# A change to a kernel

A Trainium2 kernel in raw Bass. Each change is traced through the code before it is run; then its result is given, and at the end why.

## The inputs

From the reference program:

~~~python
D_MODEL = 1024
BATCH = 1
SEQ = 256
DEPTH = 2
HEAD_DIM = 64
A_HEADS = 8
B_HEADS = 4
C_HEADS = 4
A_WIDTH = A_HEADS * HEAD_DIM
B_WIDTH = B_HEADS * HEAD_DIM
C_WIDTH = C_HEADS * HEAD_DIM
MIX_WIDTH = A_WIDTH + B_WIDTH + C_WIDTH
MOBA_BLOCK = 256
MOBA_TOPK = 3
MOBA_QCHUNK = 128
RET_CHUNK = 256
MLSTM_CHUNK = 128
PAD_MULT = 256
CONV_K = 4
RMS_EPS = 1e-6
HEAD_NORM_EPS = 1e-5
ROPE_BASE = 10000.0
SPLIT_SIZES = [A_WIDTH] * 4 + [B_WIDTH] * 4 + [C_WIDTH] * 5 + [C_HEADS, C_HEADS]
N_IN = sum(SPLIT_SIZES)
DEPTH_2 = 1
GRID_W = 64
D_MIX = D_MODEL
N_Q_HEADS = 8
N_KV_HEADS = 2
GQA_GROUP = N_Q_HEADS // N_KV_HEADS
ATTN_W = N_Q_HEADS * HEAD_DIM
KV_W = N_KV_HEADS * HEAD_DIM
LRU_W = D_MIX - ATTN_W
LRU_BLOCKS = 8
LRU_BW = LRU_W // LRU_BLOCKS
LRU_C = 8.0
CONV_W = 4
CONV_PAD_L = 2
ROPE_THETA = 10000.0
ROPE_HALF = HEAD_DIM // 2
Q_BLOCK = 128
N_EXPERTS = 32
TOP_K = 4
D_FF = D_MODEL
SWIGLU_ALPHA = 1.702
SWIGLU_LIMIT = 7.0
MOE_BLOCK = 256
NORM_EPS = 1e-5
def setup_inputs(seed=0):
    out = dict(first_inputs(seed))
    for name, value in second_inputs(seed + 1).items():
        if name != "x":
            out[name + "_2"] = value
    return out
def setup_inputs(seed=0):
    import zlib
    import numpy as np
    out = dict(_drawn_inputs(seed))
    spreads = {}
    factors = {'b_gate_2': 8.0, 'b_up_2': 24.172, 'b_down_2': 8.0}
    for name, (base, spread) in spreads.items():
        noise = np.random.default_rng([zlib.crc32(name.encode()), seed]).standard_normal(out[name].shape)
        drawn = base * np.exp(spread * noise) if base else spread * noise
        out[name] = __import__('jax').numpy.asarray(drawn.astype(out[name].dtype))
    for name, factor in factors.items():
        out[name] = (out[name] * factor).astype(out[name].dtype)
    return out
~~~

## The kernel

This version passes the check below. Parts that the changes do not touch are left out, as marked.

~~~python
from contextlib import ExitStack
import numpy as np
import concourse.bass as bass
from concourse import mybir
F32 = mybir.dt.float32
I32 = mybir.dt.int32
U32 = mybir.dt.uint32
ALU = mybir.AluOpType
ACT = mybir.ActivationFunctionType
AX = mybir.AxisListType.X
P = 128
D = 1024
S = 256
TC = S // P
KC = D // P
HD = 64
DEPTH = 2
A_HEADS, B_HEADS, C_HEADS = 8, 4, 4
# ... lines 19 to 21 left out
E = 32
TOPK = 4
T = 32
Q = P // T
QD = D // Q
# ... lines 27 to 31 left out
SCALE = HD ** -0.5
# ... lines 33 to 40 left out
TR_L, PJ_L, SC_L = 16, 18, 27
ARG_L, RES_L, POW_L = 8, 10, 4
OUT_L = 4
PJ_0, OUT_0 = 5, 2
# ... lines 45 to 49 left out
MAX_BLOCKS = 64
PACK_DOWNS, PACK_COUNT = 64, 512
TABLE = MAX_BLOCKS + S // T
# ... lines 53 to 67 left out
        at = inward // 2 if inward % 2 == 0 else pairs - 1 - inward // 2
# ... lines 69 to 71 left out
def shape_constants():
# ... lines 73 to 107 left out
    t["slot_iota"] = np.tile(np.arange(T, dtype=f), (P, Q))
    t["iota64"] = np.tile(np.arange(TABLE, dtype=f), (P, 1))
# ... lines 110 to 117 left out
    at, pos = {}, 0
    for k, v in t.items():
        at[k] = (pos, v.shape[1])
        pos += v.shape[1]
    return np.concatenate([v.astype(f) for v in t.values()], 1), at
def build(nc, ins, out):
    consts_at = ins["consts_at"]
    ctx = ExitStack()
    with ctx:
        def sb(name, shape, dt=F32):
            return ctx.enter_context(nc.sbuf_tensor(name, shape, dt))
        def sem(name):
            return ctx.enter_context(nc.semaphore(name))
# ... lines 131 to 136 left out
        const = sb("const", [P, ins["consts"].shape[1]])
        def K(name):
            a, n = consts_at[name]
            return const[:, a:a + n]
        ident, ones = K("ident"), K("ones")
# ... lines 142 to 144 left out
        xn = sb("xn", [P, TC, D])
        hT = before(1, 0, (KC, S))
# ... lines 147 to 151 left out
        roww = sb("roww", [P, D])
        qkw = sb("qkw", [P, 2, HD])
        brout = sb("brout", [P, E])
        small = sb("small", [P, 256])
        wr = sb("wr", [P, KC, E])
        mem1 = sb("mem1", [P, 8 * S])
# ... lines 158 to 162 left out
        vC = sb("vC", [P, TC, C_HEADS, HD + 1])
# ... lines 164 to 184 left out
        free_at = consts_at["swap"][0]
# ... lines 186 to 208 left out
        top_at = sb("top_at", [P, TC, 8], U32)
# ... lines 210 to 213 left out
        at = [0]
        def piece(*shape):
            n = int(np.prod(shape))
            a = mem2[:, at[0]:at[0] + n]
            at[0] += n
            return a if len(shape) == 1 else a.rearrange("p (c n) -> p c n", c=shape[0])
        logits, mask, expL, gates = (piece(TC, E) for _ in range(4))
        top, top_atf, place = piece(TC, 8), piece(TC, 8), piece(TC, E)
        negL, rsum = piece(TC), piece(TC)
        nblk, ncum, packed_high, packed_low = (piece(E) for _ in range(4))
        slot_at, slot_gate = piece(TC, TABLE), piece(TC, TABLE)
# ... lines 225 to 230 stand in the diff
        gates_down = const[2 * E:3 * E, free_at + D:free_at + D + S]
        xs_sb, xT, hT_sb, y_sb = (mem1[:, QD * i:QD * (i + 1)] for i in range(4))
        h_sb, g_sb = (mem1[0:2 * T, 512 * i:512 * (i + 1)] for i in (2, 3))
        hT_all = x_mem[:, SLOT:SLOT + HIDDEN * QD]
        u_sb, tanh_g = (const[0:2 * T, free_at + D + 512 * i:free_at + D + 512 * (i + 1)] for i in range(2))
# ... lines 236 to 242 stand in the diff
        spread, at_spot, earlier = (in_use[0:E, 128 + E * i:128 + E * (i + 1)] for i in range(3, 6))
        over_of = in_use[0:2 * E, 128 + 6 * E:128 + 6 * E + S // T]
        key_col, rank, spot = (in_use[0:2 * E, 128 + 6 * E + S // T + i:129 + 6 * E + S // T + i] for i in range(3))
        weight_slot = [ring[:, n, :] for n in range(8)] + [x_mem5[:, 0:SLOT]]
        assert len(weight_slot) == RING
        bank = [ctx.enter_context(nc.psum_tensor(f"bank{i}", [P, 512], F32)) for i in range(8)]
        PJ, TR, SC = bank[0:4], bank[4:6], bank[6:8]
        LB = [bank[6], bank[7], bank[5], bank[4]]
        OUT = [bank[2], bank[3], bank[6], bank[7]]
        GB, UB, YB, XGB = bank[0], bank[1], bank[4], bank[5]
        HTB, XTB = YB[:, 0:QD], YB[:, QD:2 * QD]
        LAST_HTB = GB[:, 0:QD]
        x_in, consts_in = [sem(f"x_in{c}") for c in range(TC)], sem("consts_in")
        rows_in = sem("rows_in")
        ident_in = sem("ident_in")
        params_in, roww_in = sem("params_in"), sem("roww_in")
        w_in_slot = [sem(f"w_in_slot{i}") for i in range(SLOTS + 2)]
        expert_in = [sem(f"expert_in{i}") for i in range(RING)]
        half_used, down_used = sem("half_used"), sem("down_used")
        banks_clear = sem("banks_clear")
        load_begun = sem("load_begun")
        x_ready, xh_ready, sq_ready = sem("x_ready"), sem("xh_ready"), sem("sq_ready")
        xn_ready = sem("xn_ready")
        xw_ready = sem("xw_ready")
        tr_ready, tr_used = sem("tr_ready"), sem("tr_used")
        pj_ready, pj_used = sem("pj_ready"), sem("pj_used")
        sc_ready, sc_used = sem("sc_ready"), sem("sc_used")
        out_ready = sem("out_ready")
        act_arg, act_res = sem("act_arg"), sem("act_res")
        pow_arg, pow_res = sem("pow_arg"), sem("pow_res")
        probs_ready = sem("probs_ready")
        decay_ready, decay_squared = sem("decay_ready"), sem("decay_squared")
        qkC_ready, rotB_ready = sem("qkC_ready"), sem("rotB_ready")
        yC_ready, yB_ready = sem("yC_ready"), sem("yB_ready")
        fills = sem("fills")
        dve_step = sem("dve_step")
        xc_ready, lru_w_in, lru_w_zero = sem("xc_ready"), sem("lru_w_in"), sem("lru_w_zero")
        qk_ready, lru_ready, y2_ready = sem("qk_ready"), sem("lru_ready"), sem("y2_ready")
        bias_in, bdown_in, wr_in = sem("bias_in"), sem("bdown_in"), sem("wr_in")
        mask_ready, gates_ready, count_ready = sem("mask_ready"), sem("gates_ready"), sem("count_ready")
# ... lines 283 to 288 stand in the diff
               "selg", "gt", "gt_out", "bsel", "bias", "out", "weighted")}
        class Steps:
            def __init__(self, eng, s, base=0):
                self.eng, self.s, self.base, self.n = eng, s, base, 0
            def go(self, i):
                i.then_inc(self.s, 1)
                self.n += 1
            def wait(self):
                self.eng.wait_ge(self.s, self.base + self.n)
            def do(self, i):
                self.go(i)
                self.wait()
# ... lines 301 to 324 left out
        def _(sp):
            sp.dma_start(x[:, 0, :], ins["x"][0, 0:P, :]).then_inc(x_in[0], 16)
            sp.dma_start(const[:, 0:2 * P], ins["consts"][:, 0:2 * P]).then_inc(ident_in, 16)
            def load(slot, dst, src):
                sp.dma_start(dst, src).then_inc(w_in_slot[slot], 16)
# ... lines 330 to 332 left out
            def slot_free(turn, l):
                if turn >= SLOTS:
                    sp.wait_ge(pj_ready, l * PJ_L + (PJ_0 + 2 * (turn - SLOTS + 1)))
                elif turn in (3, 4):
                    sp.wait_ge(out_ready, l * OUT_L + (OUT_0 - 4 + turn))
                else:
                    sp.wait_ge(pj_ready, l * PJ_L + [1, 3, 5, 0, 0, 1][turn])
                sp.sem_inc(load_begun, 1)
            for l in range(DEPTH):
                w_in, w_out = ins["w_in"][l], ins["w_out"][l]
                for turn in range(LAYER_TURNS - 1):
# ... lines 344 to 348 left out
                    if l == 0 and turn == 2:
                        sp.dma_start(const[:, 2 * P:], ins["consts"][:, 2 * P:]).then_inc(consts_in, 16)
                    if l == 0 and turn == 3:
                        for dst, src in param_loads:
                            sp.dma_start(dst, src).then_inc(params_in, 16)
# ... lines 354 to 361 left out
            def load_turn(e, at, n):
                name, h = (GATE_UP_LOADS + DOWN_LOADS)[at]
                src = ins[name][0, e, 512 * h:512 * (h + 1), :]
                sp.dma_start(weight_slot[n % RING], src.rearrange("a (p c) n -> p (a c n)", p=P)).then_inc(expert_in[n % RING], 16)
# ... lines 366 to 371 left out
                return (e + 1, at) if at < 4 else (e, at)
            def free_before_experts(n):
                if n < 4:
                    sp.wait_ge(pj_ready, PJ_0 + DEPTH * PJ_L + [4, 4, 6, 16][n])
                elif n < 6:
                    sp.wait_ge(out_ready, OUT_0 + OUT_L * DEPTH + n)
# ... lines 378 to 384 stand in the diff
            for n in range(RING):
                free_before_experts(n)
                sp.sem_inc(load_begun, 1)
                e, at = load_of(n)
                load_turn(slice(e, e + 1), at, n)
            def reload(one, first_n, turns):
                through, expert = {}, {}
                for n in range(first_n, first_n + turns):
# ... lines 393 to 395 left out
                    if at < 2:
                        sp.wait_ge(half_used, through[e])
                    elif at < 4:
                        sp.wait_ge(ex["g"], through[e])
                    elif at == 4:
                        sp.wait_ge(down_used, through[e])
                    else:
                        sp.wait_ge(ex["y"], through[e] + 1)
                    sp.sem_inc(load_begun, 1)
# ... lines 405 to 414 left out
            sp.wait_ge(count_ready, 5)
# ... lines 416 to 419 left out
            for h in range(2):
                part = slice(512 * h, 512 * (h + 1))
                sp.wait_ge(xn_ready, 2 * DEPTH + 3 + h + 1)
                sp.dma_start(out[0, P:2 * P, part], xn[:, 1, part]).then_inc(out_done, 16)
            sp.wait_ge(out_done, 16 * 3)
        @block.gpsimd
        def _(pool):
            def load(dst, src, s):
                pool.dma_start(dst, src).then_inc(s, 16)
            pool.memset(vC[:, :, :, HD:HD + 1], 1.0).then_inc(fills, 1)
# ... lines 430 to 434 left out
            def power(at, n):
                pow_count[0] += 1
                pool.wait_ge(pow_arg, pow_count[0])
                pool.tensor_tensor(small[:, 32 + at:32 + at + n], small[:, at:at + n], minus_half[:, 0:n],
                                   ALU.pow).then_inc(pow_res, 1)
# ... lines 440 to 451 left out
            pool.wait_ge(x_ready, 2 * DEPTH + 4)
            load(roww[:, :], ins["norm2_g_2"][0].partition_broadcast(P), roww_in)
            power2(20)
            pool.wait_ge(y2_ready, 2)
            load(bias[0:E, :], ins["b_gate_2"][0], bias_in)
            load(bias[E:2 * E, :], ins["b_up_2"][0], bias_in)
# ... lines 458 to 463 stand in the diff
                at = pool.value_load(hid_at[0:1, bass.ds(j + 1, 1)], min_val=0, max_val=(HIDDEN - 1) * QD)
                pool.wait_ge(ex["ht_out"], j + 3)
                pool.wait_ge(ex["y"], j + 1)
                pool.tensor_copy(hT_sb, hT_all[:, bass.ds(at, QD)]).then_inc(ex["hs"], 1)
            pool.wait_ge(count_ready, 5)
# ... lines 469 to 473 left out
        def _(act):
# ... lines 475 to 484 left out
            for l in range(DEPTH):
# ... lines 486 to 502 left out
                for c in range(TC):
# ... lines 504 to 509 left out
                    half_square(x, c, 1, xn, 64).then_inc(sq_ready, 1)
# ... lines 511 to 569 left out
            for c in range(TC):
# ... lines 571 to 577 left out
                half_square(xn, c, 1, unread[1], 68).then_inc(sq_ready, 1)
# ... lines 579 to 585 left out
            A(lam(1), lam(0), ACT.Exp).then_inc(act_res, 1)
# ... lines 587 to 599 left out
            for d in range(2):
                for g in range(2):
                    for h in range(2):
                        b = unit2(6 + 4 * d + 2 * g + h)
                        for j in range(2):
                            c = 2 * h + j
                            i = A(gate[d][g][:, c, :], b[:, S * j:S * (j + 1)], ACT.Tanh, scale=0.5,
                                  bias=half_b[:, 8 * g + 4 * d + c:8 * g + 4 * d + c + 1])
# ... lines 608 to 613 left out
            def exponentials(pair):
                act.wait_ge(act_arg, DEPTH * ARG_L + SCORES_ARG[pair])
                for j in range(2):
                    for c in range(TC):
                        n = 2 * j + c
                        i = A(p2[:, 2 * (pair % 2) + j, S * c:S * (c + 1)], score_banks(pair)[j][:, S * c:S * (c + 1)], ACT.Exp,
                              scale=SCALE, bias=neg2[:, 4 * (pair % 2) + n:4 * (pair % 2) + n + 1],
                              accum_out=sum2[:, 4 * (pair % 2) + n:4 * (pair % 2) + n + 1])
                i.then_inc(act_res, 1)
            for d in range(2):
                arg2()
                A(decay2[d][:, :, :], gate[d][0][:, :, :], ACT.Exp).then_inc(decay_ready, 1)
# ... lines 626 to 634 left out
            decay_square(1)
            exponentials(3)
            for d in range(2):
                act.wait_ge(act_arg, DEPTH * ARG_L + ONE_MINUS_ARG[d])
                A(gate[d][0][:, :, :], gate[d][0][:, :, :], ACT.Sqrt, scale=-1.0).then_inc(act_res, 1)
            for n, (dst, src) in enumerate(((sqA, ao), (sqL, gate[0][0]))):
# ... lines 641 to 658 stand in the diff
            act.wait_ge(count_ready, 5)
            def turned_hidden(j, src=HTB):
                at = act.value_load(hid_at[0:1, bass.ds(j, 1)], min_val=0, max_val=(HIDDEN - 1) * QD)
# ... lines 662 to 669 stand in the diff
                act.wait_ge(ex["ht"], j + 1)
                A(xT, XTB, ACT.Copy).then_inc(ex["xt_out"], 1)
                turned_hidden(j)
                act.wait_ge(ex["gc"], j + 1)
                A(tanh_g, g_sb, ACT.Tanh, scale=SWIGLU_ALPHA / 2).then_inc(ex["eg"], 1)
            blocks = act.value_load(n_total[0:1, 0:1], min_val=E, max_val=MAX_BLOCKS - 1)
# ... lines 676 to 678 left out
            unread = ring[:, 0, 0:2 * D].rearrange("p (n d) -> p n d", n=4)
# ... lines 680 to 686 left out
            act.wait_ge(pow_res, DEPTH * POW_L + 6)
# ... lines 688 to 692 left out
            act.dma_start(out[0, 0:P, :], xn[:, 0, :]).then_inc(out_done, 16)
        @block.tensor
        def _(pe):
            mm = nc.tensor.matmul
# ... lines 697 to 711 left out
            def causal_scores(b, stationary, moving, r):
                mm(b[:, 0:S], stationary[r:r + HD, 0:P], moving[r:r + HD, :], start=True, stop=True)
                return mm(b[:, S:CAUSAL], stationary[r:r + HD, P:S], moving[r:r + HD, P:S], start=True, stop=True,
                          skip_group_check=True)
            pe.sem_inc(pj_ready, PJ_0)
            pe.sem_inc(out_ready, OUT_0)
# ... lines 718 to 720 left out
            tp(TR[1][:, 0:n], rows[0:n, :], ident[0:n, 0:n]).then_inc(tr_ready, 1)
            def turn_chunk(banks, c):
                for n in range(2):
# ... lines 724 to 726 left out
                    i.then_inc(tr_ready, 1)
            for l in range(DEPTH):
# ... lines 729 to 732 left out
                def tr(u):
                    pe.wait_ge(tr_used, l * TR_L + max(u, 1))
# ... lines 735 to 757 left out
                def a_turn(pair):
                    pe.wait_ge(probs_ready, l * 4 + (pair + 1))
                    for h in (2 * pair, 2 * pair + 1):
# ... lines 761 to 763 left out
                        i.then_inc(tr_ready, 1)
                def a_out(pair):
                    b = sc([14, 17, 24, 25][pair])
                    pe.wait_ge(tr_used, l * TR_L + [9, 11, 13, 16][pair])
# ... lines 768 to 774 left out
                pe.wait_ge(xn_ready, 2 * l + 1)
                turn_chunk(tr, 0)
                pe.wait_ge(tr_used, l * TR_L + 3)
# ... lines 778 to 781 left out
                pe.wait_ge(xn_ready, 2 * l + 2)
                turn_chunk(tr, 1)
                project(pj(0), w, 0, n, range(4, KC)).then_inc(pj_ready, 1)
                pe.wait_ge(tr_used, l * TR_L + 5)
# ... lines 786 to 820 left out
                for c in range(TC):
                    b = sc(8 + c)
                    for h in range(C_HEADS):
                        o = b[:, (HD + 1) * h:(HD + 1) * (h + 1)]
                        lhs = [wC[:, h, 0:P]] if c == 0 else [wC[:, h, P:S], wC[:, h, S:CAUSAL]]
                        for s, w in enumerate(lhs):
                            i = mm(o, w, vC[:, s, h, :], start=(s == 0), stop=(s == len(lhs) - 1),
                                   skip_group_check=True)
# ... lines 829 to 841 left out
                for c in range(2):
                    b = sc(18 + c)
                    for j in range(2):
                        i = mm(b[:, S * j:S * (j + 1)], K("swap"), rawB[:, 2 * c + j, :], start=True, stop=True,
                               skip_group_check=True)
# ... lines 847 to 873 left out
                for c in range(TC):
                    for h in range(B_HEADS):
                        o = b[:, 256 * c + HD * h:256 * c + HD * (h + 1)]
                        lhs = [sB[:, h, 0:P]] if c == 0 else [sB[:, h, P:S], sB[:, h, S:CAUSAL]]
                        for s, w in enumerate(lhs):
                            i = mm(o, w, vgB[:, s, HD * h:HD * (h + 1)], start=(s == 0), stop=(s == len(lhs) - 1),
                                   skip_group_check=True)
# ... lines 881 to 904 left out
            tr_n = [2 + DEPTH * TR_L]
            def tr2(u=0):
                pe.wait_ge(tr_used, tr_n[0] - 1)
                tr_n[0] += 1
                return TR[tr_n[0] % 2]
# ... lines 910 to 921 left out
            pe.wait_ge(xn_ready, 2 * DEPTH + 1)
            turn_chunk(tr2, 0)
            pe.wait_ge(tr_used, tr_n[0])
# ... lines 925 to 928 left out
            pe.wait_ge(xn_ready, 2 * DEPTH + 2)
            turn_chunk(tr2, 1)
            project(pj2(0), w, 0, n, range(4, KC)).then_inc(pj_ready, 1)
            pe.wait_ge(tr_used, tr_n[0])
# ... lines 933 to 957 left out
            for chunks in ((4,), (0, 1), (2, 3)):
# ... lines 959 to 962 left out
                i.then_inc(tr_ready, 1)
            pe.wait_ge(tr_used, tr_n[0])
# ... lines 965 to 967 left out
            def turn2(pair):
                pe.wait_ge(probs_ready, DEPTH * 4 + pair + 1)
                for j in range(2):
# ... lines 971 to 975 left out
                    i.then_inc(tr_ready, 1)
            def out2(pair):
                pe.wait_ge(tr_used, tr_n[0])
# ... lines 979 to 984 left out
                i.then_inc(tr_ready, 1)
            w = [slot_cols(4, 512), slot_cols(5, 512)]
            def attn_rows(ks, first, chunks=range(TC)):
                pe.wait_ge(y2_ready, 1 if first else 2)
# ... lines 989 to 1009 left out
            attn_rows((1, 3), False).then_inc(out_ready, 1)
            def lru_rows(n):
# ... lines 1012 to 1014 left out
                i.then_inc(out_ready, 1)
            sums = tr2()
            assert sums is LB[3]
            def square_sums(s, sq):
                pe.wait_ge(act_res, DEPTH * RES_L + SQUARE_RES[s])
                for c in range(TC):
                    for k in range(LC):
                        i = mm(sums[:, 2 * s + c:2 * s + c + 1], sq[:, k, P * c:P * (c + 1)], ones[:, 0:1], start=(k == 0),
                               stop=(k == LC - 1), skip_group_check=True)
                return i
            square_sums(0, sqA)
            pe.wait_ge(lru_ready, 1)
            lru_rows(0)
            square_sums(1, sqL).then_inc(tr_ready, 1)
            lru_rows(1)
# ... lines 1030 to 1036 stand in the diff
            def pairs_of(a):
                return a.rearrange("s (p c) -> s p c", c=2)
            def gather(dst):
                for c in range(TC):
                    for q in range(Q):
                        i = mm(pairs_of(dst[quarter[q], 0:QD]), sel[:, c, :], contracted(xn[:, c, :], q), start=(c == 0),
                               stop=(c == TC - 1), skip_group_check=True)
                return i
# ... lines 1045 to 1066 left out
            def biases():
                for q in range(Q):
                    of = slice(E * (q // 2), E * (q // 2 + 1))
                    i = mm(gate_up_bank(q), bsel[of, :], bias[of, 512 * (q % 2):512 * (q % 2 + 1)], start=True, stop=False,
                           skip_group_check=True)
                i.then_inc(ex["bias"], 1)
            def add_up(turn):
                for q in range(Q):
                    c = (q + turn) % 2
                    half = slice(QD * (q % 2), QD * (q % 2 + 1))
                    i = mm(OUT[2 * c + q // 2][:, half], gT[quarter[q], P * c:P * (c + 1)], y_sb[quarter[q], :],
                           start=False, stop=False, skip_group_check=True)
                return i
            def turn_rows(c):
                pe.wait_ge(x_ready, 2 * DEPTH + 5 + c)
                for n in range(2):
                    if c:
# ... lines 1084 to 1110 stand in the diff
            counts, totals = PJ[0], PJ[1]
            mm(counts[:, 0:E], before, mask[:, 0, :], start=True, stop=True)
            mm(counts[:, E:2 * E], ones, mask[:, 0, :], start=True, stop=False, skip_group_check=True)
            mm(counts[:, E:2 * E], before, mask[:, 1, :], start=False, stop=True, skip_group_check=True).then_inc(out_ready, 1)
            mm(totals[:, 0:E], ones, mask[:, 0, :], start=True, stop=False, skip_group_check=True)
            mm(totals[:, 0:E], ones, mask[:, 1, :], start=False, stop=True, skip_group_check=True)
            for m in range(2):
                for c in range(TC):
# ... lines 1119 to 1131 stand in the diff
            pe.wait_ge(ex["xs_out"], 1)
            turn_tokens2(UB, xs_sb).then_inc(ex["xt"], 1)
            pe.wait_ge(first_ready, 1)
            pe.wait_ge(earlier_ready, 1)
            b = tr2()
            for m in range(2):
                i = mm(b[E * m:E * (m + 1), 0:1], earlier, blocks_of[0:E, :], start=True, stop=True, skip_group_check=True)
            i.then_inc(tr_ready, 1)
            b = tr2()
# ... lines 1141 to 1144 left out
            mm(b[0:1, S + E:S + 2 * E], K("expert_no")[0:E, :], at_spot, start=True, stop=True,
               skip_group_check=True).then_inc(tr_ready, 1)
# ... lines 1147 to 1151 left out
            b = tr2()
            for n, src in enumerate((placeT, gatesT)):
                for c in range(TC):
                    o = TABLE * (2 * n + c)
                    i = mm(b[:, o:o + TABLE], src[:, P * c:P * (c + 1)], of_expert[0:E, :], start=True, stop=True,
                           skip_group_check=True)
            i.then_inc(tr_ready, 1)
# ... lines 1159 to 1165 stand in the diff
                return i
            def gate_up(downs, j, weights):
                pe.wait_ge(ex["xt_out"], j + 1)
                gate_up_product(weights(0), weights(1), 0, range(4)).then_inc(half_used, 1)
                pe.wait_ge(ex["sel"], j + 2)
                pe.wait_ge(ex["gt_out"], downs + 1)
                gather(XGB).then_inc(ex["xs"], 1)
                gate_up_product(weights(2), weights(3), 1, range(4)).then_inc(ex["g"], 1)
                pe.wait_ge(ex["y_out"], downs + 1)
                pe.wait_ge(ex["xs_out"], j + 2)
# ... lines 1176 to 1182 left out
                pe.sem_inc(banks_clear, 1)
                biases()
            def down(last, j, weights):
                pe.wait_ge(ex["selg"], j * TC + TC)
                pe.wait_ge(ex["xs_out"], last + 1)
                pe.wait_ge(ex["gt_out"], j + 1)
# ... lines 1189 to 1191 left out
                pe.wait_ge(ex["y_out"], j + 1)
                pe.sem_inc(banks_clear, 1)
# ... lines 1194 to 1206 left out
            def gate_up_then_down(e, one, at, rounds):
# ... lines 1208 to 1212 left out
                first = before_e + downs
# ... lines 1214 to 1229 left out
            pe.sem_inc(banks_clear, 1)
# ... lines 1231 to 1242 left out
            pe.wait_ge(ex["bias"], blocks + 1)
# ... lines 1244 to 1246 left out
            pe.sem_inc(banks_clear, 1)
# ... lines 1248 to 1250 left out
            pe.wait_ge(ex["y_out"], blocks + 1)
            pe.wait_ge(ex["gt_out"], blocks + 1)
# ... lines 1253 to 1256 left out
        def _(v):
            tt, ts, stt = v.tensor_tensor, v.tensor_scalar, v.scalar_tensor_tensor
            def bc(a, n):
                return a.unsqueeze(2).to_broadcast([a.shape[0], a.shape[1], n])
            for c in range(TC):
                v.wait_ge(x_in[c], 16)
                v.sem_inc(x_ready, 1)
            st = Steps(v, dve_step)
            n_sq, n_pow, n_tr = [0], [0], [1]
            def powered(i):
                i.then_inc(pow_arg, 1)
                n_pow[0] += 1
                v.wait_ge(pow_res, n_pow[0])
            def tr2():
                n_tr[0] += 1
                v.wait_ge(tr_ready, n_tr[0])
                return TR[n_tr[0] % 2]
            def tr2_done(i):
                i.then_inc(tr_used, 1)
            def mean_square(c):
                n_sq[0] += 1
                v.wait_ge(sq_ready, n_sq[0])
                stt(out=small[:, c:c + 1], in0=small[:, 64 + 2 * c:65 + 2 * c], scalar=RMS_EPS,
                    in1=small[:, 65 + 2 * c:66 + 2 * c], op0=ALU.add, op1=ALU.add).then_inc(pow_arg, 1)
            def normalised(c):
                n_pow[0] += 1
                v.wait_ge(pow_res, n_pow[0])
# ... lines 1284 to 1300 left out
            for l in range(DEPTH):
# ... lines 1302 to 1393 left out
                tri = K("tri").unsqueeze(1).unsqueeze(1).to_broadcast([P, C_HEADS, 2, P])
# ... lines 1395 to 1613 left out
            v.wait_ge(pow_res, n_pow[0])
# ... lines 1615 to 1646 left out
            def weighted(src, key, chunks, first, ready):
                for n, c in enumerate(chunks):
                    i = ts(yT[:, first + c, :], src[:, c, :], col(key, c), None, ALU.mult)
                    i.then_inc(ready, 1) if n == len(chunks) - 1 else st.go(i)
            def maxima2(pair):
# ... lines 1652 to 1656 left out
                st.wait()
# ... lines 1658 to 1688 left out
            v.wait_ge(tr_used, n_tr[0])
# ... lines 1690 to 1705 left out
            v.sem_inc(tr_used, 1)
# ... lines 1707 to 1711 left out
            st.wait()
# ... lines 1713 to 1718 left out
            v.sem_inc(tr_used, 1)
            def add_rows(bank, n, at, last=False):
                c, part = n // 2, slice(512 * (n % 2), 512 * (n % 2 + 1))
                i = stt(out=x[:, c, part], in0=bank[:, :], scalar=small[:, at + c:at + c + 1], in1=x[:, c, part], op0=ALU.mult,
                        op1=ALU.add)
                i.then_inc(x_ready, 1) if last else st.go(i)
            for c in range(TC):
                for n in (2 * c, 2 * c + 1):
                    v.wait_ge(out_ready, OUT_0 + OUT_L * DEPTH + 1)
                    add_rows(PJ[n], n, 32)
                st.wait()
                for n in (2 * c, 2 * c + 1):
                    v.wait_ge(out_ready, OUT_0 + OUT_L * DEPTH + 2 + n)
# ... lines 1732 to 1767 stand in the diff
            st.wait()
            arg2(ts(negL.unsqueeze(2), top[:, :, 0:1], -1.0, None, ALU.mult))
# ... lines 1770 to 1786 stand in the diff
            st.go(v.tensor_reduce(rsum, gates, AX, ALU.add))
# ... lines 1788 to 1798 stand in the diff
            st.do(v.tensor_copy(mine, PJ[1][0:2 * E, E:E + 1]))
            st.go(ts(lower, key_row, key_col, None, ALU.is_lt))
            st.do(ts(over_of, K("filled")[0:2 * E, :], mine, None, ALU.is_lt))
            st.go(v.tensor_reduce(rank, lower, AX, ALU.add))
            v.tensor_reduce(blocks_of, over_of, AX, ALU.add).then_inc(first_ready, 1)
            st.wait()
            blocks = K("iota64")
            st.do(stt(out=spot_terms, in0=blocks[0:2 * E, 0:E], scalar=rank, in1=K("spot_of_rank")[0:2 * E, :], op0=ALU.is_equal,
                      op1=ALU.mult))
# ... lines 1808 to 1813 stand in the diff
            ts(earlier, b[0:E, 0:E], spot[0:E, :], None, ALU.is_gt).then_inc(earlier_ready, 1)
            v.wait_ge(earlier_ready, 1)
            v.sem_inc(tr_used, 1)
            v.wait_ge(first_ready, 1)
            b = tr2()
# ... lines 1819 to 1825 stand in the diff
            b = tr2()
            st.do(ts(placeT, b[0:E, 0:S], slot_0[0:E, :], None, ALU.add))
            stt(out=of_expert, in0=blocks[0:2 * E, :], scalar=block_1, in1=of_expert, op0=ALU.is_lt, op1=ALU.mult).then_inc(tables_ready, 1)
            v.tensor_copy(n_blocks[0:1, :], b[0:1, S:S + E]).then_inc(counts_0, 1)
            v.tensor_copy(expert_at[0:1, :], b[0:1, S + E:S + 2 * E]).then_inc(count_ready, 1)
            st.go(v.tensor_copy(nblk[0:1, :], b[0:1, S:S + E]))
            st.wait()
            v.wait_ge(count_ready, 2)
            v.wait_ge(counts_0, 1)
            v.sem_inc(tr_used, 1)
            st.go(v.tensor_tensor_scan(ncum[0:1, :], ones[0:1, 0:E], nblk[0:1, :], 0.0, ALU.mult, ALU.add))
            b = tr2()
# ... lines 1838 to 1844 stand in the diff
            v.tensor_copy(n_through[:, :], ncum).then_inc(count_ready, 1)
            st.go(ts(packed_high[:, 1:E], nblk[:, 1:E], float(PACK_COUNT), -float(PACK_COUNT + PACK_DOWNS), ALU.mult, ALU.add))
# ... lines 1847 to 1860 stand in the diff
            chunked = lambda a: a.rearrange("q (c p) -> q p c", c=4)
            natural = lambda a: a.rearrange("q (p c) -> q p c", c=4)
# ... lines 1863 to 1868 stand in the diff
                v.wait_ge(half_used, j + 1)
                of = of_expert[0:2 * E, bass.ds(j + 1, 1)].to_broadcast([2 * E, T])
                v.tensor_copy(bsel, of).then_inc(ex["bsel"], 1)
                v.wait_ge(ex["g"], j + 1)
                ts(g_sb, GB[0:2 * T, :], SWIGLU_LIMIT, None, ALU.min).then_inc(ex["gc"], 1)
                v.wait_ge(ex["uc"], j + 1)
                st2.do(ts(u_sb, u_sb, SWIGLU_LIMIT, -SWIGLU_LIMIT, ALU.min, ALU.max))
                v.wait_ge(ex["gc"], j + 1)
                st2.do(stt(out=u_sb, in0=u_sb, scalar=1.0, in1=g_sb, op0=ALU.add, op1=ALU.mult))
# ... lines 1878 to 1882 left out
            def down(j):
                v.wait_ge(ex["gt"], j + 1)
                v.wait_ge(ex["added"], j + 1)
                v.tensor_copy(gT, XGB[:, 0:S]).then_inc(ex["gt_out"], 1)
# ... lines 1887 to 1891 left out
                v.tensor_copy(y_sb, YB[:, 0:QD]).then_inc(ex["y_out"], 1)
# ... lines 1893 to 1898 left out
            with v.Fori(1, E) as e:
                before_e = number(n_first, bass.ds(e - 1, 1), 0, MAX_BLOCKS - 2)
                downs = number(n_blocks, bass.ds(e - 1, 1), 1, S // T)
                first = number(n_first, bass.ds(e, 1), 0, MAX_BLOCKS - 2)
# ... lines 1903 to 1907 left out
            first = number(n_first, slice(E - 1, E), 0, MAX_BLOCKS - 2)
# ... lines 1909 to 1911 left out
            v.wait_ge(roww_in, 48)
            v.wait_ge(ex["out"], 1)
            for n in (2, 3, 0, 1):
# ... lines 1915 to 1917 left out
                tt(xn[:, c, part], OUT[n][:, :], roww[:, part], ALU.mult).then_inc(ex["weighted"], 1)
# ... lines 1919 to 1922 left out
            for h in range(2):
                part = slice(512 * h, 512 * (h + 1))
                ts(xn[:, 1, part], xn[:, 1, part], small[:, 33:34], None, ALU.mult).then_inc(xn_ready, 1)
# ... lines 1926 to 1929 left out
def kernel(**inputs):
# ... lines 1931 to 1934 left out
    tables, where = shape_constants()
# ... lines 1936 to 1944 left out
~~~

## The check

Each version is built for the chip and then run in the instruction-level simulator with its race detector on. The run must end, and the outputs must be finite and agree with the reference within bounds. A version can fail by a data race, a semaphore race, a deadlock, NaN or inf, wrong values, a read of memory that it has not written, or a refusal by the build. The simulator fills memory that was never written with NaN and refuses most reads of bytes that still belong to an earlier tile.

## Change 1, to the kernel above

~~~diff
--- before.py
+++ after.py
@@ -225,6 +225,12 @@
         of_expert = piece(TABLE)[0:2 * E, :]
         blocks_of, block_0, block_1, slot_0, mine = (piece(1)[0:2 * E, :] for _ in range(5))
         n_total = sb("n_total", [P, 1], I32)
+        in_use = vC[:, :, :, :].rearrange("p c h d -> p (c h d)")
+        quarter = [slice(T * q, T * (q + 1)) for q in range(Q)]
+        stacked = piece(E)
+        w2q = const[:, free_at + 2 * D + S:free_at + 2 * D + 2 * S]
+        logitsT = mem1[:, 6 * QD:7 * QD]
+        same = in_use[:, 128:128 + TC * TOPK * E].rearrange("p (c k e) -> p c k e", c=TC, k=TOPK)
         gatesT = mem4[0:E, D:D + S]
         placeT = mem4[0:E, D + S:D + 2 * S]
         bias, bdown = const[0:2 * E, free_at:free_at + D], const[2 * E:3 * E, free_at:free_at + D]
@@ -236,7 +242,6 @@
         flat = lambda a: a[:, :, :].rearrange("p c n -> p (c n)")
         selg = flat(cg)[:, 0:TC * P].rearrange("p (c n) -> p c n", c=TC)
         gT = flat(cg)[:, TC * P:TC * P + S]
-        in_use = vC[:, :, :, :].rearrange("p c h d -> p (c h d)")
         sel = in_use[:, 0:TC * T].rearrange("p (c n) -> p c n", c=TC)
         bsel = in_use[0:2 * E, TC * T:TC * T + T]
         lower, spot_terms, key_row = (in_use[0:2 * E, 128 + E * i:128 + E * (i + 1)] for i in range(3))
@@ -283,6 +288,8 @@
         tables_ready, first_ready = sem("tables_ready"), sem("first_ready")
         x_used, bias_added, counts_0 = sem("x_used"), sem("bias_added"), sem("counts_0")
         spread_ready, at_spot_ready, earlier_ready = sem("spread_ready"), sem("at_spot_ready"), sem("earlier_ready")
+        rows0_turned, hT0_ready, w2q_ready, stacked_ready = (sem(n) for n in ("rows0_turned", "hT0_ready", "w2q_ready", "stacked_ready"))
+        logitsT_ready, logitsT_out, exp_ready, zeroed = (sem(n) for n in ("logitsT_ready", "logitsT_out", "exp_ready", "zeroed"))
         out_done = sem("out_done")
         ex = {n: sem("ex_" + n) for n in
               ("sel", "xs", "xs_out", "xt", "xt_out", "g", "uc", "gc", "eg", "h", "ht", "ht_out", "hs", "y", "y_out", "sum", "added",
@@ -378,7 +385,7 @@
                 elif n == 6:
                     sp.wait_ge(x_ready, 2 * DEPTH + 6)
                 elif n == 7:
-                    sp.wait_ge(out_ready, OUT_0 + OUT_L * DEPTH + 7)
+                    sp.wait_ge(logitsT_ready, 2)
                 else:
                     sp.wait_ge(xn_ready, 2 * DEPTH + 3)
                     sp.wait_ge(x_used, 1)
@@ -458,6 +465,9 @@
             load(bdown[:, :], ins["b_down_2"][0], bdown_in)
             power2(4)
             power2(2)
+            pool.memset(y_sb, 0.0).then_inc(zeroed, 1)
+            pool.memset(gT, 0.0).then_inc(zeroed, 1)
+            pool.memset(h_sb, 0.0).then_inc(zeroed, 1)
             pool.wait_ge(xn_ready, 2 * DEPTH + 3)
             load(roww[:, :], ins["final_g_2"].partition_broadcast(P), roww_in)
             def next_hidden(j):
@@ -641,18 +651,27 @@
                 act.wait_ge(act_arg, DEPTH * ARG_L + 11 + n)
                 A(dst[:, :, :], src[:, :, :], ACT.Square).then_inc(act_res, 1)
             n_arg[0] = DEPTH * ARG_L + 12
+            act.wait_ge(roww_in, 32)
+            for q in range(Q):
+                w2 = roww[quarter[q], :].rearrange("k (h p b c) -> k h b p c", h=2, b=2, c=2)[:, q // 2, q % 2, :, :]
+                A(w2q[quarter[q], :].rearrange("k (p c) -> k p c", c=2), w2, ACT.Copy).then_inc(w2q_ready, 1)
             for c in range(TC):
                 act.wait_ge(x_ready, 2 * DEPTH + 5 + c)
                 i = A(xn[:, c, :], x[:, c, :], ACT.Square, accum_out=small[:, 64 + c:65 + c])
                 i.then_inc(act_res, 1)
+                if c == 0:
+                    act.wait_ge(rows0_turned, 1)
+                    A(hT[:, 0:4, 0:P], PJ[0][:, :].rearrange("p (k s) -> p k s", k=4), ACT.Copy).then_inc(hT0_ready, 1)
+            A(expL[:, 0, 0:1], ones[:, 0:1], ACT.Exp).then_inc(exp_ready, 1)
+            act.wait_ge(pow_res, DEPTH * POW_L + 5)
+            for c in range(TC):
+                i = A(xn[:, c, :], x[:, c, :], ACT.Copy, scale=small[:, 32 + c:33 + c])
+            i.then_inc(xn_ready, 1)
+            act.wait_ge(exp_ready, 1)
             arg2()
             for c in range(TC):
                 i = A(expL[:, c, :], logits[:, c, :], ACT.Exp, bias=negL[:, c:c + 1])
             i.then_inc(act_res, 1)
-            act.wait_ge(ex["xs"], 1)
-            by_chunk = lambda a: a.rearrange("q (p c) -> q c p", c=2)
-            as_chunks = lambda a: a.rearrange("q (c p) -> q c p", c=2)
-            A(as_chunks(xs_sb), by_chunk(GB[:, 0:QD]), ACT.Copy).then_inc(ex["xs_out"], 1)
             act.sem_inc(ex["ht_out"], 1)
             act.wait_ge(ex["xt"], 1)
             A(xT, UB[:, 0:QD], ACT.Copy).then_inc(ex["xt_out"], 1)
@@ -662,8 +681,6 @@
                 act.wait_ge(ex["ht"], j + 1)
                 A(hT_all[:, bass.ds(at, QD)], src, ACT.Copy).then_inc(ex["ht_out"], 1)
             def gate_up(j):
-                act.wait_ge(ex["xs"], j + 2)
-                A(as_chunks(xs_sb), by_chunk(XGB[:, 0:QD]), ACT.Copy).then_inc(ex["xs_out"], 1)
                 act.wait_ge(ex["g"], j + 1)
                 act.wait_ge(ex["h"], j + 1)
                 A(u_sb, UB[2 * T:4 * T, :], ACT.Copy).then_inc(ex["uc"], 1)
@@ -1030,7 +1047,6 @@
             lru_rows(2)
             pe.wait_ge(tr_used, tr_n[0])
             lru_rows(3)
-            quarter = [slice(T * q, T * (q + 1)) for q in range(Q)]
             cols_of = [slice(QD * q, QD * (q + 1)) for q in range(Q)]
             def contracted(a, q):
                 return a.rearrange("k (h p b c) -> k h b p c", h=2, b=2, c=2)[:, q // 2, q % 2, :, :]
@@ -1084,27 +1100,42 @@
                         b = tr2()
                     else:
                         b = PJ[n]
-                        tr_n[0] += 1
+                        tr_n[0] += n
                     for k in range(4):
                         i = tp(b[:, P * k:P * (k + 1)], x[:, c, P * (4 * n + k):P * (4 * n + k + 1)], ident)
-                    i.then_inc(tr_ready, 1)
+                    i.then_inc(tr_ready if (c, n) != (0, 0) else rows0_turned, 1)
             def route(c):
                 for k in range(KC):
-                    i = mm(PJ[c][:, 0:E], hT[:, k, P * c:P * (c + 1)], wr[:, k, :], start=(k == 0), stop=(k == KC - 1))
-                i.then_inc(out_ready, 1)
-            def begin_sums(n):
-                c, h = n // 2, n % 2
-                return mm(OUT[n][:, :], ident, x[:, c, 512 * h:512 * (h + 1)], start=True, stop=False, skip_group_check=True)
+                    i = mm(PJ[c][quarter[k % 4], 0:P], wr[:, k, :], hT[:, k, P * c:P * (c + 1)], start=(k < 4), stop=(k >= 4),
+                           skip_group_check=True)
+                i.then_inc(logitsT_ready, 1)
+            def turn_logits(c):
+                at = 2 * P + E * c
+                mm(PJ[0][:, at:at + E], logitsT[:, P * c:P * (c + 1)], stacked, start=True, stop=True,
+                   skip_group_check=True).then_inc(out_ready, 1)
+            def begin_sums(n, h):
+                c, at = n // 2, 512 * (n % 2) + QD * h
+                return mm(OUT[n][:, QD * h:QD * (h + 1)], ident, x[:, c, at:at + QD], start=True, stop=False, skip_group_check=True)
             turn_rows(0)
             first_turned = tr_n[0]
+            begin_sums(0, 0)
+            begin_sums(0, 1)
             turn_rows(1)
             pe.wait_ge(wr_in, 16)
+            pe.wait_ge(hT0_ready, 1)
             pe.wait_ge(tr_used, first_turned)
             route(0)
+            begin_sums(1, 0)
             pe.wait_ge(tr_used, tr_n[0])
             route(1)
-            for n in range(4):
-                i = begin_sums(n)
+            begin_sums(1, 1)
+            pe.wait_ge(stacked_ready, 1)
+            for c in range(TC):
+                pe.wait_ge(logitsT_out, c + 1)
+                turn_logits(c)
+            for n in (2, 3):
+                for h in range(2):
+                    i = begin_sums(n, h)
             i.then_inc(x_used, 1)
             pe.wait_ge(mask_ready, 1)
             before = K("tri")
@@ -1119,13 +1150,14 @@
                     i = mm(totals[E * m:E * (m + 1), E:E + 1], mask[:, c, :], ones[:, 0:1], start=(c == 0),
                            stop=(c == TC - 1), skip_group_check=True)
             i.then_inc(out_ready, 1)
+            pe.wait_ge(xn_ready, 2 * DEPTH + 3)
+            pe.wait_ge(ex["sel"], 1)
+            gather(GB).then_inc(ex["xs"], 1)
             pe.wait_ge(gates_ready, 1)
             b = tr2()
             for c in range(TC):
                 i = tp(b[0:E, P * c:P * (c + 1)], gates[:, c, :], ident)
             i.then_inc(tr_ready, 1)
-            pe.wait_ge(ex["sel"], 1)
-            gather(GB).then_inc(ex["xs"], 1)
             pe.wait_ge(spread_ready, 1)
             b = tr2()
             mm(b[0:2 * E, 0:E], ones[0:E, 0:2 * E], spread, start=True, stop=True).then_inc(tr_ready, 1)
@@ -1159,7 +1191,7 @@
             pe.sem_inc(ex["y"], 1)
             pe.wait_ge(counts_0, 1)
             expert_0 = pe.value_load(n_blocks[0:1, 0:1], min_val=1, max_val=S // T)
-            pe.wait_ge(tr_used, tr_n[0])
+            pe.wait_ge(zeroed, 3)
             def turn_hidden(dst=HTB):
                 for c in range(4):
                     i = tp(dst[:, 2 * T * c:2 * T * (c + 1)], h_sb[:, P * c:P * (c + 1)], ident[0:2 * T, 0:2 * T])
@@ -1732,36 +1764,36 @@
                     add_rows(LB[n], n, 34, last=n % 2)
             v.wait_ge(x_ready, 2 * DEPTH + 6)
             iota = K("slot_iota")
-            def select(at0, at1, ready):
-                st2.go(ts(sel[:, 0, :], iota[:, 0:T], at0, None, ALU.is_equal))
-                ts(sel[:, 1, :], iota[:, 0:T], at1, None, ALU.is_equal).then_inc(ready, 1)
-            for c in range(TC):
-                for n in range(2):
-                    b = tr2() if c else PJ[n]
-                    if c == 0:
-                        n_tr[0] += 1
-                        v.wait_ge(tr_ready, n_tr[0])
-                    tr2_done(v.tensor_copy(hT[:, 4 * n:4 * n + 4, P * c:P * (c + 1)], b[:, :].rearrange("p (k s) -> p k s", k=4)))
+            by_chunk = lambda a: a.rearrange("q (p c) -> q c p", c=2)
+            as_chunks = lambda a: a.rearrange("q (c p) -> q c p", c=2)
+            def select(at0, at1, ready, of=K("slot_iota")[:, 0:T]):
+                st2.go(ts(sel[:, 0, :], of, at0, None, ALU.is_equal))
+                ts(sel[:, 1, :], of, at1, None, ALU.is_equal).then_inc(ready, 1)
+            def turned_rows(c, n):
+                b = tr2()
+                if c == 0:
+                    b = PJ[n]
+                tr2_done(v.tensor_copy(hT[:, 4 * n:4 * n + 4, P * c:P * (c + 1)], b[:, :].rearrange("p (k s) -> p k s", k=4)))
+            turned_rows(0, 1)
+            turned_rows(1, 0)
             act_done(14)
             ts(small[:, 0:2], small[:, 64:66], 1.0 / D, NORM_EPS, ALU.mult, ALU.add).then_inc(pow_arg, 1)
-            st.go(v.memset(y_sb, 0.0))
-            st.go(v.memset(h_sb, 0.0))
-            st.go(v.memset(gT, 0.0))
-            st.go(tt(K("tri"), K("tri"), ident, ALU.subtract))
+            turned_rows(1, 1)
+            v.tensor_reduce(stacked, ident.rearrange("p (q e) -> p e q", q=Q), AX, ALU.add).then_inc(stacked_ready, 1)
             tt(bsel[:, :], ident[0:2 * E, 0:1].to_broadcast([2 * E, T]), ident[0:2 * E, E:E + 1].to_broadcast([2 * E, T]),
                ALU.add).then_inc(ex["bsel"], 1)
+            v.wait_ge(logitsT_ready, 1)
+            v.tensor_copy(logitsT[:, 0:P], PJ[0][:, 0:P]).then_inc(logitsT_out, 1)
+            st.go(tt(K("tri"), K("tri"), ident, ALU.subtract))
+            v.wait_ge(logitsT_ready, 2)
+            v.tensor_copy(logitsT[:, P:2 * P], PJ[1][:, 0:P]).then_inc(logitsT_out, 1)
             v.tensor_copy(hid_at[:, :], K("hid_at")).then_inc(count_ready, 1)
             n_pow[0] += 1
             v.wait_ge(pow_res, n_pow[0])
-            v.wait_ge(roww_in, 32)
-            for c in range(TC):
-                i = stt(out=xn[:, c, :], in0=x[:, c, :], scalar=small[:, 32 + c:33 + c], in1=roww[:, :], op0=ALU.mult,
-                        op1=ALU.mult)
-                i.then_inc(xn_ready, 1) if c else st.go(i)
             for c in range(TC):
                 v.wait_ge(out_ready, OUT_0 + OUT_L * DEPTH + 6 + c)
-                st.go(stt(out=logits[:, c, :], in0=PJ[c][:, 0:E], scalar=small[:, 32 + c:33 + c], in1=brout[:, :],
-                          op0=ALU.mult, op1=ALU.add))
+                st.go(stt(out=logits[:, c, :], in0=PJ[0][:, 2 * P + E * c:2 * P + E * (c + 1)], scalar=small[:, 32 + c:33 + c],
+                          in1=brout[:, :], op0=ALU.mult, op1=ALU.add))
             st.wait()
             for c in range(TC):
                 st.go(v.max(out=top[:, c, :], in_=logits[:, c, :]))
@@ -1770,17 +1802,9 @@
             for c in range(TC):
                 st.go(v.max_index(top_at[:, c, :], top[:, c, :], logits[:, c, :]))
             st.wait()
-            st.do(v.tensor_copy(top_atf, top_at[:, :, :]))
-            for k in range(TOPK):
-                for c in range(TC):
-                    at = top_atf[:, c, k:k + 1]
-                    if k == 0:
-                        i = ts(mask[:, c, :], K("iota64")[:, 0:E], at, None, ALU.is_equal)
-                    else:
-                        i = stt(out=mask[:, c, :], in0=K("iota64")[:, 0:E], scalar=at, in1=mask[:, c, :], op0=ALU.is_equal, op1=ALU.add)
-                    i.then_inc(mask_ready, 1) if (k, c) == (TOPK - 1, TC - 1) else st.go(i)
-                if k < TOPK - 1:
-                    st.wait()
+            st.do(tt(same, K("iota64")[:, 0:E].unsqueeze(1).unsqueeze(1).to_broadcast([P, TC, TOPK, E]),
+                     top_at[:, :, 0:TOPK].unsqueeze(3).to_broadcast([P, TC, TOPK, E]), ALU.is_equal))
+            v.tensor_reduce(mask, same.rearrange("p c k e -> p c e k"), AX, ALU.add).then_inc(mask_ready, 1)
             act_done(15)
             v.wait_ge(mask_ready, 1)
             st.do(tt(gates, expL, mask, ALU.mult))
@@ -1788,11 +1812,10 @@
             v.wait_ge(out_ready, OUT_0 + OUT_L * DEPTH + 8)
             st.do(stt(out=place, in0=PJ[0][:, 0:2 * E].rearrange("p (c e) -> p c e", c=2), scalar=1.0, in1=mask,
                       op0=ALU.add, op1=ALU.mult))
-            st.go(v.reciprocal(rsum, rsum))
-            st.do(ts(place, place, -1.0, None, ALU.add))
+            st2 = st
+            select(place[:, 0, 0:1], place[:, 1, 0:1], ex["sel"], of=K("iota64")[:, 1:T + 1])
+            st.do(v.reciprocal(rsum, rsum))
             tt(gates, gates, bc(rsum, E), ALU.mult).then_inc(gates_ready, 1)
-            st2 = st
-            select(place[:, 0, 0:1], place[:, 1, 0:1], ex["sel"])
             v.wait_ge(out_ready, OUT_0 + OUT_L * DEPTH + 9)
             st.go(tt(key_row, PJ[1][0:2 * E, 0:E], K("key_row")[0:2 * E, :], ALU.add))
             st.go(tt(key_col, PJ[1][0:2 * E, E:E + 1], K("key_col")[0:2 * E, :], ALU.add))
@@ -1808,6 +1831,9 @@
             st.do(v.tensor_reduce(spot, spot_terms, AX, ALU.add))
             ts(spread, ident[0:E, 0:E], spot[0:E, :], None, ALU.mult).then_inc(spread_ready, 1)
             ts(at_spot, blocks[0:E, 0:E], spot[0:E, :], None, ALU.is_equal).then_inc(at_spot_ready, 1)
+            v.wait_ge(w2q_ready, 4)
+            v.wait_ge(ex["xs"], 1)
+            tt(as_chunks(xs_sb), by_chunk(GB[:, 0:QD]), by_chunk(w2q), ALU.mult).then_inc(ex["xs_out"], 1)
             b = tr2()
             tr2_done(v.tensor_copy(gatesT, b[0:E, 0:S]))
             b = tr2()
@@ -1819,7 +1845,7 @@
             first = b[0:2 * E, 0:1]
             st.go(v.tensor_copy(block_0, first))
             st.go(tt(block_1, blocks_of, first, ALU.add))
-            tr2_done(ts(slot_0, first, float(T), None, ALU.mult))
+            tr2_done(ts(slot_0, first, float(T), -1.0, ALU.mult, ALU.add))
             st.wait()
             v.wait_ge(tr_used, n_tr[0])
             st.go(ts(of_expert, blocks[0:2 * E, :], block_0, None, ALU.is_ge))
@@ -1838,7 +1864,11 @@
             tables = b[:, 0:4 * TABLE].rearrange("p (n c j) -> p n c j", n=2, c=TC)
             st.do(stt(out=slot_at, in0=blocks.unsqueeze(1).to_broadcast([P, TC, TABLE]), scalar=-float(T),
                       in1=tables[:, 0, :, :], op0=ALU.mult, op1=ALU.add))
-            v.wait_ge(ex["xs"], 1)
+            tr2_done(ts(slot_gate, tables[:, 1, :, :], 0.5, None, ALU.mult))
+            v.wait_ge(tr_used, n_tr[0])
+            v.sem_inc(ex["gt_out"], 1)
+            v.sem_inc(ex["y_out"], 1)
+            v.sem_inc(ex["h"], 1)
             select(slot_at[:, 0, 1:2], slot_at[:, 1, 1:2], ex["sel"])
             tt(n_first[:, :], ncum, nblk, ALU.subtract).then_inc(count_ready, 1)
             v.tensor_copy(n_total[:, :], ncum[:, E - 1:E]).then_inc(count_ready, 1)
@@ -1847,14 +1877,9 @@
             st.do(stt(out=packed_low[:, 1:E], in0=nblk[:, 0:E - 1], scalar=float(PACK_DOWNS - 1), in1=ncum[:, 0:E - 1],
                       op0=ALU.mult, op1=ALU.add))
             tt(packed[:, 1:E], packed_high[:, 1:E], packed_low[:, 1:E], ALU.add).then_inc(count_ready, 1)
-            tr2_done(ts(slot_gate, tables[:, 1, :, :], 0.5, None, ALU.mult))
             st.go(v.tensor_copy(gates_down, gatesT))
             st.wait()
-            v.wait_ge(tr_used, n_tr[0])
             v.wait_ge(count_ready, 5)
-            v.sem_inc(ex["gt_out"], 1)
-            v.sem_inc(ex["y_out"], 1)
-            v.sem_inc(ex["h"], 1)
             for c in range(TC):
                 ts(selg[:, c, :], iota, slot_at[:, c, 0:1], slot_gate[:, c, 0:1], ALU.is_equal, ALU.mult).then_inc(ex["selg"], 1)
             st_main = st.base + st.n
@@ -1863,6 +1888,8 @@
             def gate_up(j, step):
                 st2 = Steps(v, dve_step, step)
                 v.wait_ge(ex["xs"], j + 2)
+                v.wait_ge(ex["bias"], j + 1)
+                tt(as_chunks(xs_sb), by_chunk(XGB[:, 0:QD]), by_chunk(w2q), ALU.mult).then_inc(ex["xs_out"], 1)
                 for c in range(TC):
                     i = ts(sel[:, c, :], iota[:, 0:T], slot_at[:, c, bass.ds(j + 2, 1)], None, ALU.is_equal)
                     i.then_inc(ex["sel"], 1) if c else st2.go(i)
~~~

### Trace

1. Hunks in order.
- Names: `in_use` (alias of `vC`) moves up. `quarter` moves up too, from the PE block. New are `stacked` (mem2), `w2q` (const), `logitsT` (mem1 columns 1536:1792) and `same` (`in_use` 128:384).
- Semaphores: eight added.
- SP: ring slot 7 waits for `logitsT_ready` 2.
- Pool: the memsets of `y_sb`, `gT` and `h_sb` move here and increment `zeroed`.
- ACT: fills `w2q`, copies PJ[0] to `hT`, warms Exp, writes `xn`; loses the `xs_sb` copies.
- PE: `turn_rows` counts differently, `route` is transposed and split over quadrants, `turn_logits` is new, `begin_sums` is halved and moved, `gather(GB)` moves up, one `tr_used` wait becomes `zeroed`.
- DVE: new `turned_rows`, `logitsT` copies, mask by one compare and one reduce, `select` against a shifted iota, `xs_sb` product, earlier `slot_gate`.

2. Spaces. `vC` holds 2·4·65 = 520 columns, so `same` (128:384) fits and misses `sel` (0:64) and `bsel` (64:96). `key_row`, `lower` and `spot_terms` overlap it, but `key_row` is written after `out_ready` +9, which follows PE's wait on `mask_ready`, raised by the reduce that reads `same`. `logitsT` overlaps `g_sb`, which is first written after `ex["g"]`, on PE after `turn_logits`. The widths of mem2 and const are left out.

3. Shifted placement. Is the lost `-1.0` made up? `place` is now one larger. Block 0 selects against `iota64[1:33]`, and `slot_0` becomes `first*T - 1`, so `placeT` is as before. Unselected tokens give 0, which is not in 1..32. Closed.

4. `w2q`. For quarter q the rearrangement of `roww` is the one in `contracted`, [32,128,2], stored as `(p c)`, which matches `pairs_of`. The DVE product has one PSUM input (`GB` or `XGB`) and one SBUF input, which is legal. `roww` is reloaded only after `xn_ready` 2·DEPTH+3, raised by ACT behind its four `w2q` copies. `xn` is now x times the rms scale, and the weight enters in `xs_sb`. Closed. Whether `wr` already carries the weight is unaffected: `route` still reads `hT`, turned from x.

5. `tr` counters. Let PE have `tr_n` = N before `turn_rows(0)`. The (0,0) turn adds 0 and raises `rows0_turned`; (0,1) adds 1. Then (1,0) and (1,1) take N+2 and N+3. On DVE `turned_rows(0,1)`, `(1,0)` and `(1,1)` each call `tr2()` once, so the counters and bank parity agree. Closed.

6. Removed `pe.wait_ge(tr_used, tr_n[0])`. Could PE write bank 4 or 5 while DVE reads `tables`? DVE does `tr2_done(ts(slot_gate, ...))`, waits for `tr_used`, then increments `gt_out`, `y_out` and `h`. PE's `gather(XGB)` waits for `gt_out` downs+1, so bank 5 is ordered. The line that calls `turn_hidden` is left out, so bank 4 rests on lines not seen.

7. `begin_sums`, early call. Which bank does it write, and who still reads it? `PJ = bank[0:4]` and `OUT = [bank[2], bank[3], bank[6], bank[7]]`, so OUT[0] is PJ[2]. PE now runs:
`turn_rows(0)`: `pe.wait_ge(x_ready, 2 * DEPTH + 5 + c)` with c = 0, that is 9, then eight transposes into PJ[0] and PJ[1];
`begin_sums(0, 0)` and `begin_sums(0, 1)`: matmuls into bank 2, columns 0:256 and 256:512;
`turn_rows(1)`: only here the wait for `x_ready` 10.

8. DVE side. The loop `for c in range(TC)` runs:
c = 0: `add_rows(PJ[0], 0, 32)`, `add_rows(PJ[1], 1, 32)`, `st.wait()`, `add_rows(LB[0], ...)`, `add_rows(LB[1], ..., last=1)`, and the last raises `x_ready`.
c = 1: `add_rows(PJ[2], 2, 32)`, `add_rows(PJ[3], 3, 32)`, `st.wait()`, then LB[2] and LB[3], the last raising `x_ready` again.
The wait after the loop, `v.wait_ge(x_ready, 2 * DEPTH + 6)`, names the second increment 10, so the first is 9. The read of PJ[2] therefore comes after the increment that releases PE.

9. Is anything else between PE and that read? Neither `begin_sums` nor the c = 0 branch of `turn_rows` has another wait. DVE marks the PJ[2] add with `st.go`, on `dve_step`, which nothing on this PE path awaits. Before the change all four `begin_sums` followed `turn_rows(1)`, hence `x_ready` 10. PE's write of bank 2 and DVE's read of the attention rows in bank 2 are now unordered. The Trainium skill's PSUM page states that a TensorE write and a VectorE read in one bank and quadrant at once collide, and that software must order them. DVE may well win in time, since PE has eight transposes to do, but no semaphore makes it so.

10. Bank 3: `begin_sums(1, 0)` follows `tr_used` at `first_turned`, raised by `turned_rows(0, 1)` after DVE's wait for `x_ready` 10. That one is ordered.

11. `turn_logits`. Both chunks write bank 0, at columns 256:288 and 288:320. DVE waits for `out_ready` +6 and reads chunk 0 from bank 0 while `turn_logits(1)` needs only `logitsT_out` 2, given earlier by DVE. Nothing holds chunk 0's read until chunk 1's matmul ends: a second possible bank conflict, at different columns.

12. Halved `begin_sums`, written bits. Each half has `start=True`. The PSUM page says such a matmul clears the bits over the whole 2 KiB bank in its quadrants. Half 1 of OUT[n] clears the bits of half 0; `add_up` then uses `start=False` and would overwrite columns 0:256, losing the residual x there. So finite wrong values would follow in half of each output bank, if the run went that far.

13. Other new waits. `v.wait_ge(ex["bias"], j + 1)` asks for biases that PE issues before block j's product, already behind `ex["xs"]` j+2. PE's `stacked_ready`, `hT0_ready` and `logitsT_out` waits are met by work that depends on earlier PE steps only. No cycle appears.

14. Ranking. The unordered write of bank 2 against DVE's read of PJ[2] is met first and exists on every schedule, since no wait links them. The shared bank 0 for logits comes next, then the cleared written bits. The forecast is a data race on bank 2.

Verdict before the run: it fails with a data race (chance of passing: 4 in 100).

### Result

The version failed with a data race.

~~~text
PsumBankConflict: PSUM bank conflict (core 0): PE WRITE(bank2) and the earlier DVE READ(bank2) both use PSUM bank 2, partitions 0-31, and nothing orders them: the earlier instruction is DVE instruction #475 and engine PE is only synchronized with DVE instructions through #474.
Prior Instruction I-5027 : DVE TensorScalarPtr wait:S[out_ready]>=11 out=[dt.float32@x_mem_set+1024:[[7936, 128], [1, 512]]] in=[dt.float32@bank2_set:[[512, 128], [1, 512]], dt.float32@small_set+33:[[256, 128], [1, 1]], dt.float32@x_mem_set+1024:[[7936, 128], [1, 512]]] op0=AluOpType.mult reverse0=False op1=AluOpType.add reverse1=False apply_transpose=False is_tensor_scalar_addr=False is_scalar_tensor_tensor=True is_tensor_tensor_scan=False negate_second_output=False  update:S[dve_step]++1
Current Instruction I-2409 :  PE Matmult out=[dt.float32@bank2_set:[[512, 128], [1, 256]]] in=[dt.float32@x_mem_set:[[7936, 128], [1, 256]], dt.float32@const_set:[[4050, 128], [1, 128]]] start_tensor_calc=True stop_tensor_calc=False tile_size=(128, 128) tile_position=(0, 0) 
~~~

## Trying a fix

Steps 7 to 9 found it: the PE write is `begin_sums(0, 0)` into columns 0:256 of bank 2; DVE #475 is the `PJ[2]` add, one past the released #474. Waiting for `x_ready` 10 first orders them. Steps 11 and 12 are mended too.

~~~diff
--- before.py
+++ after.py
@@ -1116,10 +1116,10 @@
             def begin_sums(n, h):
                 c, at = n // 2, 512 * (n % 2) + QD * h
-                return mm(OUT[n][:, QD * h:QD * (h + 1)], ident, x[:, c, at:at + QD], start=True, stop=False, skip_group_check=True)
+                return mm(OUT[n][:, QD * h:QD * (h + 1)], ident, x[:, c, at:at + QD], start=(h == 0), stop=False, skip_group_check=True)
             turn_rows(0)
             first_turned = tr_n[0]
+            turn_rows(1)
             begin_sums(0, 0)
             begin_sums(0, 1)
-            turn_rows(1)
             pe.wait_ge(wr_in, 16)
             pe.wait_ge(hT0_ready, 1)
@@ -1792,5 +1792,5 @@
             v.wait_ge(pow_res, n_pow[0])
             for c in range(TC):
-                v.wait_ge(out_ready, OUT_0 + OUT_L * DEPTH + 6 + c)
+                v.wait_ge(out_ready, OUT_0 + OUT_L * DEPTH + 7)
                 st.go(stt(out=logits[:, c, :], in0=PJ[0][:, 2 * P + E * c:2 * P + E * (c + 1)], scalar=small[:, 32 + c:33 + c],
                           in1=brout[:, :], op0=ALU.mult, op1=ALU.add))
~~~

`turn_rows(1)` waits for `x_ready` 10, after the `PJ[2]` add, so bank 2 is ordered. Both logits reads now follow both `turn_logits` writes. Half 1 no longer clears half 0's written bits; it finds its own clear and overwrites. No increment count changes, and no new wait cycle appears. The hidden risk is space shared by `w2q` or `stacked` with left-out lines, and bank 4 without the removed `tr_used` wait. Chance of passing: 77 in 100.

The patched version passed the check.

The run confirms that the patched version ends race-free with values in bounds; it was not run on a chip. The move cures the bank 2 fault and gives up overlapping `begin_sums(0, ...)` with DVE's second-chunk adds; the `+ 7` wait delays the first logits read until the second write. The start-flag and logits hunks were not tested alone, so the run does not prove either needed.

## Why change 1 failed

The deciding rule, from the Trainium skill's PSUM page, is that TensorE and VectorE accesses to one bank and quadrant must be ordered by software. Before the change, every `begin_sums` followed `turn_rows(1)`, and its wait on `x_ready` covered the reads of all four output banks.

A chip is exposed too: overlap raises `PSUM_COLLISION`, and an early write destroys the attention rows. The eight transposes before the write do not order it after the read. Neither outcome was run on a chip.

The trace in hindsight. Steps 7 to 9 decided it and hold. The message confirms the bank, the engines and the missing order.

The first failure came before steps 11 and 12 could show. The patched version mends both in the same try: one wait now covers both logits writes, and only the first half of each bank clears the written bits.

Step 6 left bank 4 to unprinted lines, and step 13 rests partly on an unprinted first `biases()` call. The patch touches neither place, and the passing run showed no fault in them.

To carry over. When a matmul is moved earlier, list the reads and writes that other engines still make in its PSUM bank and quadrants. Check that a wait, direct or through a chain of waits, orders the matmul after each one that it must follow.
